# A change to a kernel

A Trainium2 kernel in Tile for eight cores. Each change is traced through the code before it is run; then its result is given, and at the end why.

## The inputs

From the reference program:

~~~python
D_MODEL = 1024
BATCH = 1
SEQ = 2048
DEPTH = 1
GRID_W = 64
D_MIX = 1024
EPS = 1e-6
HG_HEADS = 4
HG_DK = 128
HG_DV = 128
HG_KW = HG_HEADS * HG_DK
HG_VW = HG_HEADS * HG_DV
CHUNK = 64
ATT_HEADS = 8
ATT_KV_HEADS = 2
ATT_DH = 64
ATT_GROUP = ATT_HEADS // ATT_KV_HEADS
ATT_QW = ATT_HEADS * ATT_DH
ATT_KVW = ATT_KV_HEADS * ATT_DH
ROPE_THETA = 10000.0
Q_BLOCK = 128
D_IN = 2 * HG_KW + HG_KW + 2 * HG_VW + ATT_QW + 2 * ATT_KVW
D_FF = -(-8 * D_MODEL // (3 * 256)) * 256
kernel_name = "hybrid_hgrn2_axial_gqa_encoder"
_drawn_inputs = setup_float32
def setup_float32(seed: int = 0) -> dict:
    key = jax.random.key(0)
    ks = jax.random.split(key, 16)
    f32 = jnp.float32
    gain = lambda k, shape: 1.0 + 0.02 * jax.random.normal(k, shape, f32)
    return {
        "x": jax.random.normal(ks[0], (BATCH, SEQ, D_MODEL), f32),
        "norm1_w": gain(ks[1], (DEPTH, D_MODEL)),
        "w_in": jax.random.normal(ks[2], (DEPTH, D_MODEL, D_IN), f32) * D_MODEL ** -0.5,
        "lb_logits": 0.5 * jax.random.normal(ks[3], (2, DEPTH + 1, HG_KW), f32),
        "hg_norm_w": gain(ks[4], (DEPTH, HG_DV)),
        "q_norm_w": gain(ks[5], (DEPTH, ATT_DH)),
        "k_norm_w": gain(ks[6], (DEPTH, ATT_DH)),
        "att_norm_w": gain(ks[7], (DEPTH, ATT_QW)),
        "w_out": jax.random.normal(ks[8], (DEPTH, D_MIX, D_MODEL), f32) * D_MIX ** -0.5,
        "norm2_w": gain(ks[9], (DEPTH, D_MODEL)),
        "w_gate_up": jax.random.normal(ks[10], (DEPTH, D_MODEL, 2 * D_FF), f32) * D_MODEL ** -0.5,
        "w_down": jax.random.normal(ks[11], (DEPTH, D_FF, D_MODEL), f32) * D_FF ** -0.5,
        "final_norm_w": gain(ks[12], (D_MODEL,)),
    }
def setup_float32(seed=0):
    import zlib
    import numpy as np
    out = dict(_drawn_inputs(seed))
    spreads = {}
    factors = {'lb_logits': 3.491,
     'hg_norm_w': 7.853,
     'q_norm_w': 4.456,
     'k_norm_w': 4.398,
     'att_norm_w': 4.717,
     'norm2_w': 4.733,
     'final_norm_w': 2.893}
    for name, (base, spread) in spreads.items():
        noise = np.random.default_rng([zlib.crc32(name.encode()), seed]).standard_normal(out[name].shape)
        drawn = base * np.exp(spread * noise) if base else spread * noise
        out[name] = jnp.asarray(drawn.astype(out[name].dtype))
    for name, factor in factors.items():
        out[name] = (out[name] * factor).astype(out[name].dtype)
    return out
def setup_inputs():
    return {k: jnp.asarray(v).astype(jnp.bfloat16) for k, v in setup_float32(0).items()}
~~~

## The kernel

This version passes the check below.

~~~python
import numpy as np
import concourse.bass as bass
from concourse.libnrt import TRN2_NUM_CORES_PER_NODE, PhysicalAddress
from concourse.replica_groups import get_dma_mask_from_physical, logical_to_physical_core_id
from concourse import mybir
from concourse.kernels.custom_comms.mesh import tile_mesh_allgather_device, tile_mesh_alltoall_device
ACT = mybir.ActivationFunctionType
ALU = mybir.AluOpType
AX = mybir.AxisListType
F32 = mybir.dt.float32
BF = mybir.dt.bfloat16
U8 = mybir.dt.uint8
GROUPS = [list(range(8))]
ROW = ("core_a", "core_b", "hbm")
EPS = 1e-6
def input_shard_spec():
    return {"x": (None, ROW, None)}
def _rope_table():
    t = np.arange(2048)
    freqs = 10000.0 ** (-np.arange(0, 32, 2, dtype=np.float32) / np.float32(32))
    row = (t // 64).astype(np.float32)
    col = (t % 64).astype(np.float32)
    ang = np.concatenate([row[:, None] * freqs, col[:, None] * freqs], axis=-1).astype(np.float32)
    return np.concatenate([np.cos(ang), np.sin(ang)], axis=-1).astype(np.float32)
def _masks():
    s = np.arange(128)[:, None]
    t = np.arange(128)[None, :]
    return np.concatenate([s <= t, s >= t], axis=1).astype(np.uint8)
def kernel(tc, ins, outs):
    nc = tc.nc
    out = outs[0][0]
    x_in = ins["x"][0]
    w_in = ins["w_in"][0].rearrange("(k p) c -> p k c", p=128)
    w_out = ins["w_out"][0].rearrange("(k p) c -> p k c", p=128)
    w_gu = ins["w_gate_up"][0].rearrange("(k p) c -> p k c", p=128)
    w_dn = ins["w_down"][0].rearrange("(k p) c -> p k c", p=128)
    rope_dram = nc.inline_tensor(_rope_table(), name="rope_tab")
    mask_dram = nc.inline_tensor(_masks(), name="mask_tab")
    ident_dram = nc.inline_tensor(np.eye(128, dtype=np.float32).astype(mybir.dt.np(BF)) if hasattr(mybir.dt, "np") else _bf_eye(), name="ident_tab")
    pid = nc.sync.partition_id()
    V, S, G, T, D = nc.vector, nc.scalar, nc.gpsimd, nc.tensor, nc.sync
    def bc(ap, shape):
        return ap.to_broadcast(shape)
    from contextlib import ExitStack
    with ExitStack() as st:
        P = st.enter_context(tc.sbuf_pool(name="persist", bufs=1))
        W = st.enter_context(tc.sbuf_pool(name="wts", bufs=1))
        R = st.enter_context(tc.sbuf_pool(name="rot", bufs=2))
        PS = st.enter_context(tc.psum_pool(name="ps", bufs=2))
        eps_t = P.tile([128, 1], F32, name="eps_t")
        V.memset(eps_t[:], EPS)
        warm = P.tile([128, 1], F32, name="warm")
        S.activation(warm[:], eps_t[:], ACT.Tanh)
        x_sb = P.tile([128, 2, 1024], BF, name="x_sb")
        for t in range(2):
            D.dma_start(out=x_sb[:, t, :], in_=x_in[t * 128:(t + 1) * 128, :])
        n1b = P.tile([128, 1024], BF, name="n1b", tag="bw", bufs=1)
        D.dma_start(out=n1b[:], in_=ins["norm1_w"][0].partition_broadcast(128))
        ident = P.tile([128, 128], BF, name="ident")
        D.dma_start(out=ident[:], in_=ident_dram[:, :])
        prow = P.tile([64, 128], BF, name="prow")
        G.memset(prow[:], 0.0)
        D1 = dict(tag="u8", bufs=11)
        D2 = dict(tag="d2", bufs=11)
        wkv = W.tile([128, 8, 256], BF, name="wkv", **D2)
        D.dma_start(out=wkv[:], in_=w_in[:, :, 3072:3328])
        wsec = {}
        def load_sec(name, c0):
            w = W.tile([128, 8, 512], BF, name="w_" + name, **D1)
            D.dma_start(out=w[:], in_=w_in[:, :, c0:c0 + 512])
            wsec[name] = w
        qkw = P.tile([128, 2, 64], BF, name="qkw")
        D.dma_start(out=qkw[:, 0, :], in_=ins["q_norm_w"][0].partition_broadcast(128))
        D.dma_start(out=qkw[:, 1, :], in_=ins["k_norm_w"][0].partition_broadcast(128))
        rope = P.tile([128, 2, 64], F32, name="rope")
        D.dma_start(out=rope[:], in_=rope_dram[bass.ds(pid * 256, 256), :].rearrange("(t p) c -> p t c", p=128))
        load_sec("ff", 512)
        load_sec("fb", 1024)
        D.dma_start(out=prow[13:29, :], in_=ins["lb_logits"].rearrange("d l (h p) -> (d l h) p", p=128))
        D.dma_start(out=prow[8:12, :], in_=ins["att_norm_w"][0].rearrange("(k p) -> k p", p=128))
        D.dma_start(out=prow[12:13, :], in_=ins["hg_norm_w"][:, :])
        D.dma_start(out=prow[29:37, :], in_=ins["norm2_w"][0].rearrange("(k p) -> k p", p=128))
        load_sec("aq", 2560)
        load_sec("uq", 0)
        load_sec("ug", 2048)
        load_sec("ui", 1536)
        mask = P.tile([128, 2, 128], U8, name="mask")
        D.dma_start(out=mask[:], in_=mask_dram[:, :].rearrange("p (d t) -> p d t", d=2))
        vr = W.tile([128, 2, 1024], BF, name="vr", **D2)
        vi = vr[:, 0, :].rearrange("p (t f) -> p t f", t=2)
        rmask = vr[:, 1, :]
        mS = W.tile([128, 2, 2, 4, 128], BF, name="mS", **D2)
        ones = P.tile([128, 128], BF, name="ones")
        G.memset(ones[:], 1.0)
        nhalf = P.tile([128, 16], F32, name="nhalf")
        G.memset(nhalf[:], -0.5)
        G.memset(mS[:], 0.0)
        G.memset(rmask, 1.0)
        G.memset(rmask.rearrange("p (c t) -> p c t", t=64)[:, :, 0:1], 0.0)
        def rstd_of(dst, ss, n, inv):
            G.tensor_scalar(out=dst, in0=ss, scalar1=inv, scalar2=EPS, op0=ALU.mult, op1=ALU.add)
            G.tensor_tensor(out=dst, in0=dst, in1=nhalf[:, 0:n], op=ALU.pow)
        hT = W.tile([128, 8, 256], BF, name="hT", **D2)
        for t in range(2):
            h = R.tile([128, 1024], BF, name="h", tag="hrow")
            ss = R.tile([128, 1], F32, name="ss1", tag="ss1")
            S.activation(h[:], x_sb[:, t, :], ACT.Square, accum_out=ss[:])
            rs = R.tile([128, 1], F32, name="rs1", tag="rs1")
            rstd_of(rs[:], ss[:], 1, 1.0 / 1024)
            for hf in (slice(0, 512), slice(512, 1024)):
                hlast = V.scalar_tensor_tensor(out=h[:, hf], in0=x_sb[:, t, hf], scalar=rs[:], in1=n1b[:, hf], op0=ALU.mult, op1=ALU.mult)
            hp = PS.tile([128, 8, 128], BF, name="hp", tag="mm")
            for k in range(8):
                T.transpose(hp[:, k, :], h[:, k * 128:(k + 1) * 128], ident[:])
            V.tensor_copy(out=hT[:, 0:4, t * 128:(t + 1) * 128], in_=hp[:, 0:4])
            S.copy(out=hT[:, 4:8, t * 128:(t + 1) * 128], in_=hp[:, 4:8])
        with tc.issue_after(hlast.ins):
            qka = R.tile([128, 2, 64], F32, name="qka", tag="jb", bufs=1)
            V.scalar_tensor_tensor(out=qka[:], in0=qkw[:], scalar=-1.0, in1=qkw[:], op0=ALU.mult, op1=ALU.max)
            qkm = P.tile([128, 2], F32, name="qkm")
            V.tensor_reduce(out=qkm[:], in_=qka[:], op=ALU.max, axis=AX.X)
            shift = P.tile([128, 1], F32, name="shift")
            V.scalar_tensor_tensor(out=shift[:], in0=qkm[:, 0:1], scalar=-4.0, in1=qkm[:, 1:2], op0=ALU.mult, op1=ALU.mult)
            rt = P.tile([128, 2, 2, 4, 32], F32, name="rt")
            for qk in range(2):
                wv = qkw[:, qk, :].rearrange("p (j e) -> p j e", e=2)
                for t in range(2):
                    for kind, (cs, e) in enumerate([(0, 0), (1, 1), (1, 0), (0, 1)]):
                        sc = 0.125 if qk == 0 else 1.0
                        V.scalar_tensor_tensor(out=rt[:, t, qk, kind, :], in0=rope[:, t, cs * 32:cs * 32 + 32], scalar=sc,
                                               in1=wv[:, :, e], op0=ALU.mult, op1=ALU.mult)
        def rope_norm(ps_ap, nh, t, qk, dst_view):
            sqx = W.tile([128, 2, 8, 64], F32, name="sqx", **D2)
            sq = sqx[:, 0]
            S.activation(sq[:, 0:nh, :], ps_ap, ACT.Square)
            ssq = R.tile([128, 8], F32, name="ssq", tag="ssq")
            V.tensor_reduce(out=ssq[:, 0:nh], in_=sq[:, 0:nh, :], op=ALU.add, axis=AX.X)
            rq = R.tile([128, 8], F32, name="rq", tag="rq")
            rstd_of(rq[:, 0:nh], ssq[:, 0:nh], nh, 1.0 / 64)
            xn = sqx[:, 1]
            V.tensor_tensor(out=xn[:, 0:nh, :], in0=ps_ap, in1=bc(rq[:, 0:nh].unsqueeze(2), [128, nh, 64]), op=ALU.mult)
            xv = xn[:, 0:nh, :].rearrange("p h (j e) -> p h j e", e=2)
            tmp = W.tile([128, 4, 8, 32], F32, name="ropetmp", **D2)
            for kind, e in enumerate([0, 1, 0, 1]):
                eng = V if kind < 2 else G
                eng.tensor_tensor(out=tmp[:, kind, 0:nh, :], in0=xv[:, :, :, e],
                                  in1=bc(rt[:, t, qk, kind, :].unsqueeze(1), [128, nh, 32]), op=ALU.mult)
            V.tensor_tensor(out=dst_view[:, :, 0:32], in0=tmp[:, 0, 0:nh, :], in1=tmp[:, 1, 0:nh, :], op=ALU.subtract)
            G.tensor_tensor(out=dst_view[:, :, 32:64], in0=tmp[:, 2, 0:nh, :], in1=tmp[:, 3, 0:nh, :], op=ALU.add)
        kvp = P.tile([128, 772], BF, name="kvp")
        KV = P.tile([128, 8, 772], BF, name="KV")
        vview = kvp[:, 512:772].rearrange("p (t v d) -> p t v d", t=2, v=2)
        G.memset(vview[:, :, :, 64:65], 1.0)
        EG = mybir.EngineType
        man = ExitStack()
        man.enter_context(tc.manual_schedule(engines={EG.PE}))
        kv_ps = PS.tile([128, 2, 256], F32, name="kv_ps", tag="mm")
        for t in range(2):
            for k in range(8):
                T.matmul(kv_ps[:, t, :], lhsT=hT[:, k, t * 128:(t + 1) * 128], rhs=wkv[:, k, :], start=(k == 0), stop=(k == 7))
        def proj_T(name, use):
            ps = PS.tile([128, 4, 256], F32, name="pT_" + name, tag="st")
            for h in range(4):
                for k in range(8):
                    T.matmul(ps[:, h, :], lhsT=wsec[name][:, k, h * 128:(h + 1) * 128], rhs=hT[:, k, :],
                             start=(k == 0), stop=(k == 7))
            for h in (1, 3):
                use(slice((h - 1) * 256, (h + 1) * 256), ps[:, h - 1:h + 1, :].rearrange("p h t -> p (h t)"))
        tg = W.tile([128, 2, 1024], F32, name="tg", **D1)
        gg = W.tile([128, 2, 1032], F32, name="gg", **D1)
        bb = W.tile([128, 2, 1024], F32, name="bb", **D1)
        EE = W.tile([128, 4, 1024], BF, name="EE", **D1)
        qk3 = W.tile([128, 4, 1024], BF, name="qk3", **D1)
        G.memset(gg[:, :, 0:8], 0.0)
        def silu_of(idx):
            svt = W.tile([128, 1024], F32, name="sv", **D2)
            def use(cs, ps):
                sv = svt[:, cs]
                with tc.issue_after(lns[-1].ins):
                    tanhs.append(S.activation(sv, ps, ACT.Tanh, scale=0.5))
                V.scalar_tensor_tensor(out=qk3[:, idx, cs], in0=sv, scalar=1.0, in1=ps, op0=ALU.add, op1=ALU.mult)
            return use
        last = []
        tanhs = []
        def gate_of(d):
            def use(cs, ps):
                last.append(S.activation(tg[:, d, cs], ps, ACT.Tanh, scale=0.5))
            return use
        kzs = []
        for t in range(2):
            ps = kv_ps[:, t, :]
            S.copy(out=vview[:, t, :, 0:64], in_=ps[:, 128:256].rearrange("p (v d) -> p v d", v=2))
            kn = R.tile([128, 2, 64], F32, name="kn", tag="kn", bufs=1)
            rope_norm(ps[:, 0:128].rearrange("p (v d) -> p v d", v=2), 2, t, 1, kn[:])
            kz = R.tile([128, 2, 128], BF, name="kz", tag="kz")
            for v in range(2):
                hi, lo = (slice(0, 64), slice(64, 128)) if v == 0 else (slice(64, 128), slice(0, 64))
                V.tensor_copy(out=kz[:, v, hi], in_=kn[:, v, :])
                V.tensor_tensor(out=kz[:, v, lo], in0=kn[:, v, :], in1=kz[:, v, hi], op=ALU.subtract)
                G.memset(kz[:, v, lo.start:lo.start + 1], 1.0)
            kzs.append(kz)
        pT_ps = PS.tile([128, 64], BF, name="pT_ps", tag="mm")
        T.transpose(pT_ps[:, 0:64], prow[0:64, :], ident[0:64, 0:64])
        pT = P.tile([128, 37], F32, name="pT")
        V.tensor_copy(out=pT[:], in_=pT_ps[:, 0:37])
        n2w = pT[:, 29:37]
        attw = pT[:, 8:12]
        hgw_half = P.tile([128, 1], F32, name="hgw_half")
        V.tensor_scalar(out=hgw_half[:], in0=pT[:, 12:13], scalar1=0.5, scalar2=None, op0=ALU.mult)
        lbv = pT[:, 13:29].rearrange("p (d l h) -> p d l h", d=2, l=2)
        lth = P.tile([128, 2, 4], F32, name="lth")
        V.tensor_tensor(out=lth[:], in0=lbv[:, :, 0, :], in1=lbv[:, :, 1, :], op=ALU.subtract)
        S.activation(lth[:], lth[:], ACT.Tanh, scale=0.5)
        Ac = P.tile([128, 2, 4], F32, name="Ac")
        Bc = P.tile([128, 2, 4], F32, name="Bc")
        nAc = P.tile([128, 2, 4], F32, name="nAc")
        V.tensor_scalar(out=Ac[:], in0=lth[:], scalar1=-0.25, scalar2=0.25, op0=ALU.mult, op1=ALU.add)
        V.tensor_scalar(out=Bc[:], in0=lth[:], scalar1=0.25, scalar2=0.75, op0=ALU.mult, op1=ALU.add)
        V.tensor_scalar(out=nAc[:], in0=lth[:], scalar1=0.25, scalar2=-0.25, op0=ALU.mult, op1=ALU.add)
        proj_T("ff", gate_of(0))
        proj_T("fb", gate_of(1))
        lns = []
        for d in range(2):
            for h in range(4):
                hs = slice(h * 256, (h + 1) * 256)
                with tc.issue_after(last[-1].ins):
                    lns.append(S.activation(gg[:, d, 8 + h * 256:8 + (h + 1) * 256], tg[:, d, hs], ACT.Ln,
                                            bias=Bc[:, d, h:h + 1], scale=Ac[:, d, h:h + 1]))
                G.tensor_scalar(out=qk3[:, 1 + d, hs], in0=tg[:, d, hs], scalar1=nAc[:, d, h:h + 1],
                                scalar2=Ac[:, d, h:h + 1], op0=ALU.mult, op1=ALU.add)
        for t in range(2):
            kT_ps = PS.tile([128, 2, 128], BF, name="kT_ps", tag="mm")
            for v in range(2):
                T.transpose(kT_ps[:, v, :], kzs[t][:, v, :], ident[:])
            kv_done = S.copy(out=kvp[:, 0:512].rearrange("p (v c) -> p v c", v=2)[:, :, t * 128:(t + 1) * 128], in_=kT_ps[:])
        with tc.collective(replica_groups=GROUPS, shared_outs=[KV[:]], sems=1) as cc:
            inc = cc.remote_dma_broadcast_einops(KV[:], kvp[:], remote_sem=cc.sems[0], repeat="R p f -> S p R f")
            kv_sent = cc.last_trigger
            cc.wait_inc(cc.sems[0], inc, acquire=[KV[:]])
        def after(dma, inst):
            tc.add_manual_dep(dma.ins, inst.ins.name, mybir.DependencyInfo(mybir.DependencyClass.Sync, mybir.DependencyReason.DATA),
                              reason="weights behind the exchange")
        q_ps = []
        for t in range(2):
            ps = PS.tile([128, 512], F32, name="q_ps", tag="pv" if t == 0 else "mm")
            for k in range(8):
                T.matmul(ps[:], lhsT=hT[:, k, t * 128:(t + 1) * 128], rhs=wsec["aq"][:, k, :], start=(k == 0), stop=(k == 7))
            q_ps.append(ps)
        qz = {}
        qzA = P.tile([128, 2, 2, 4, 128], BF, name="qzA")
        qns = []
        def q_rows(t):
            qn = W.tile([128, 8, 2, 64], BF, name="qn", **D2)
            rope_norm(q_ps[t][:].rearrange("p (h d) -> p h d", d=64), 8, t, 0, qn[:, :, 0, :])
            with tc.issue_after(kv_sent.ins):
                G.tensor_copy(out=qn[:, :, 1, :], in_=qn[:, :, 0, :])
                G.memset(qn[:, 0:4, 1, 0:1], 0.0)
                G.memset(qn[:, 4:8, 0, 0:1], 0.0)
            qns.append(qn)
        q_rows(0)
        q1s = R.tile([128, 512], F32, name="q1s", tag="hrow")
        S.copy(out=q1s[:], in_=q_ps[1][:])
        q_ps[1] = q1s
        def q_T(t):
            for v in range(2):
                qT_ps = PS.tile([128, 4, 128], BF, name="qT_ps", tag="mm" if t == 0 else "pv")
                for g in range(4):
                    T.transpose(qT_ps[:, g, :], qns[t][:, v * 4 + g, :, :].rearrange("p v d -> p (v d)"), ident[:])
                z = qzA[:, t, v]
                V.tensor_copy(out=z, in_=qT_ps[:])
                qz[t, v] = z
        qin = W.tile([128, 2, 1024], BF, name="qin", **D2)
        kin = W.tile([128, 2, 1024], BF, name="kin", **D2)
        qx = W.tile([128, 2, 1024], BF, name="qx", **D2)
        kE = W.tile([128, 2, 1024], BF, name="kE", **D2)
        kp = W.tile([128, 2, 1024], BF, name="kp", **D2)
        qs = W.tile([128, 2, 512], BF, name="qs", **D2)
        V.tensor_tensor_scan(out=bb[:, 0, :], data0=rmask, data1=gg[:, 0, 8:1032], initial=0.0, op0=ALU.mult, op1=ALU.add)
        V.tensor_tensor_scan(out=bb[:, 1, :], data0=gg[:, 1, 7:1031], data1=rmask, initial=0.0, op0=ALU.add, op1=ALU.mult)
        b4 = bb[:].rearrange("p d (h c t) -> p d h c t", h=4, c=4)
        g4 = gg[:, 1, 8:1032].rearrange("p (h c t) -> p h c t", h=4, c=4)
        ref = P.tile([128, 2, 4, 4], F32, name="ref")
        tot = P.tile([128, 2, 4, 4], F32, name="tot")
        dif = P.tile([128, 2, 4, 4], F32, name="dif")
        V.tensor_copy(out=ref[:, 0], in_=b4[:, 0, :, :, 31])
        V.tensor_copy(out=tot[:, 0], in_=b4[:, 0, :, :, 63])
        V.tensor_copy(out=ref[:, 1], in_=b4[:, 1, :, :, 32])
        V.tensor_tensor(out=tot[:, 1], in0=b4[:, 1, :, :, 63], in1=g4[:, :, :, 63], op=ALU.add)
        for d in range(2):
            bv = bb[:, d, :].rearrange("p (hc t) -> p hc t", t=64)
            V.tensor_tensor(out=bv, in0=bv, in1=bc(ref[:, d].rearrange("p h c -> p (h c)").unsqueeze(2), [128, 16, 64]),
                            op=ALU.subtract)
            S.activation(EE[:, 2 * d + 1, :], bb[:, d, :], ACT.Exp, scale=(-1.0 if d == 0 else 1.0))
        V.tensor_tensor(out=dif[:], in0=tot[:], in1=ref[:], op=ALU.subtract)
        sca = P.tile([128, 2, 2, 4, 4], F32, name="sca")
        scb = P.tile([128, 2, 4, 6], F32, name="scb")
        V.memset(scb[:], 0.0)
        pairs = P.tile([128, 2, 4, 4], F32, name="pairs")
        G.memset(pairs[:], 0.0)
        for d in range(2):
            fi, se, t2 = d, 1 - d, 1 - d
            lr = (dif if d == 0 else ref)[:, d].rearrange("p h (t i) -> p h t i", i=2)
            br = (ref if d == 0 else dif)[:, d].rearrange("p h (t i) -> p h t i", i=2)
            to = tot[:, d].rearrange("p h (t i) -> p h t i", i=2)
            kEl = sca[:, 0, d].rearrange("p h (t i) -> p h t i", i=2)
            qxl = sca[:, 1, d].rearrange("p h (t i) -> p h t i", i=2)
            V.tensor_tensor(out=kEl[:, :, :, fi], in0=lr[:, :, :, fi], in1=to[:, :, :, se], op=ALU.add)
            V.tensor_copy(out=kEl[:, :, :, se], in_=lr[:, :, :, se])
            G.tensor_tensor(out=pairs[:, d].rearrange("p h (t i) -> p h t i", i=2)[:, :, :, fi], in0=lr[:, :, :, fi], in1=br[:, :, :, se], op=ALU.add)
            G.tensor_copy(out=qxl[:, :, :, fi], in_=br[:, :, :, fi])
            G.tensor_tensor(out=qxl[:, :, :, se], in0=br[:, :, :, se], in1=to[:, :, :, fi], op=ALU.add)
            G.tensor_copy(out=scb[:, d, :, 2:4], in_=qxl[:, :, t2, :])
            G.tensor_tensor(out=scb[:, d, :, 4:5], in0=to[:, :, t2, 0:1], in1=to[:, :, t2, 1:2], op=ALU.add)
            G.tensor_tensor(out=scb[:, d, :, 5:6], in0=to[:, :, 1 - t2, 0:1], in1=to[:, :, 1 - t2, 1:2], op=ALU.add)
            G.tensor_tensor(out=qxl[:, :, t2, :], in0=qxl[:, :, t2, :], in1=bc(scb[:, d, :, 5:6], [128, 4, 2]), op=ALU.add)
            G.tensor_tensor(out=scb[:, d, :, 5:6], in0=scb[:, d, :, 4:5], in1=scb[:, d, :, 5:6], op=ALU.add)
        for i in range(2):
            S.activation(sca[:, i], sca[:, i], ACT.Exp)
        S.activation(scb[:], scb[:], ACT.Exp)
        S.activation(pairs[:], pairs[:], ACT.Exp)
        kEs = []
        def ck(ap):
            return ap.rearrange("p (hc t) -> p hc t", t=64)
        def per_chunk(ap):
            return bc(ap.rearrange("p h c -> p (h c)").unsqueeze(2), [128, 16, 64])
        for d in range(2):
            V.tensor_tensor(out=kin[:, d, :], in0=qk3[:, 1 + d, :], in1=EE[:, 2 * d + 1, :], op=ALU.mult)
            kE_ = (V if d == 0 else G).tensor_tensor(out=ck(kE[:, d, :]), in0=ck(kin[:, d, :]), in1=per_chunk(sca[:, 0, d]), op=ALU.mult)
            kEs.append(kE_)
        proj_T("uq", silu_of(0))
        proj_T("ug", silu_of(3))
        for t in range(2):
            ps = PS.tile([128, 512], F32, name="i_ps", tag="pv")
            for k in range(8):
                T.matmul(ps[:], lhsT=hT[:, k, t * 128:(t + 1) * 128], rhs=wsec["ui"][:, k, :], start=(k == 0), stop=(k == 7))
            S.copy(out=vi[:, t, :], in_=ps[:])
        q_T(0)
        man.close()
        kT = W.tile([128, 2, 2, 4, 128], BF, name="kT", **D2)
        for d in range(2):
            S.activation(EE[:, 2 * d, :], bb[:, d, :], ACT.Exp, scale=(1.0 if d == 0 else -1.0))
            for t in range(2):
                ps = PS.tile([128, 4, 128], BF, name="kinT", tag="pv")
                for h in range(4):
                    T.transpose(ps[:, h, :], kE[:, d, h * 256 + t * 128:h * 256 + (t + 1) * 128], ident[:])
                (S.copy if d == 0 else V.tensor_copy)(out=kT[:, d, t], in_=ps[:])
        T0b = W.tile([128, 2, 4, 128], BF, name="T0b", **D2)
        snd = W.tile([128, 8, 66], F32, name="snd", **D2)
        rcx = W.tile([128, 10, 66], F32, name="rcx", **D2)
        snd4 = snd[:].bitcast(BF)[:, :, 0:128].rearrange("p (h f) (d v) -> p d h f v", f=2, d=2)
        sndd = snd[:, :, 64:66].rearrange("p (h f) d -> p d h f", f=2)
        oS = W.tile([128, 1024], F32, name="oS", **D2)
        for d in range(2):
            ct = []
            for t in (d, 1 - d):
                ps = PS.tile([128, 4, 128], F32, name="ctr", tag="pv")
                for h in range(4):
                    T.matmul(ps[:, h, :], lhsT=kT[:, d, t, h, :], rhs=vi[:, t, h * 128:(h + 1) * 128],
                             start=(h == 0), stop=True, skip_group_check=True)
                ct.append(ps)
            V.tensor_copy(out=T0b[:, d], in_=ct[0][:])
            cs = oS[:, d * 512:(d + 1) * 512].rearrange("p (h v) -> p h v", h=4)
            V.tensor_tensor(out=cs, in0=T0b[:, d], in1=bc(scb[:, d, :, 4:5], [128, 4, 128]), op=ALU.mult)
            V.tensor_tensor(out=snd4[:, d], in0=ct[1][:].rearrange("p h (f v) -> p h f v", f=2),
                            in1=cs.rearrange("p h (f v) -> p h f v", f=2), op=ALU.add)
            V.tensor_copy(out=sndd[:, d], in_=bc(scb[:, d, :, 5:6], [128, 4, 2]))
        tile_mesh_alltoall_device(tc, rcx[:, 1:9, :], snd[:], replica_groups=GROUPS)
        for d in range(2):
            fi, se, t2 = d, 1 - d, 1 - d
            V.tensor_tensor(out=qin[:, d, :], in0=qk3[:, 0, :], in1=EE[:, 2 * d, :], op=ALU.mult)
            qv_ = qin[:, d, :].rearrange("p (h t i s) -> p h t i s", t=2, i=2, s=64)
            G.tensor_tensor(out=ck(kp[:, d, :]), in0=ck(kin[:, d, :]), in1=per_chunk(pairs[:, d]), op=ALU.mult)
            for t in range(2):
                ps = PS.tile([128, 4, 128], F32, name="sc_ps", tag="pv")
                for i, kk in ((fi, kin), (se, kp)):
                    for h in range(4):
                        T.matmul(ps[:, h, i * 64:i * 64 + 64], lhsT=kk[:, d, h * 256 + t * 128:h * 256 + (t + 1) * 128],
                                 rhs=qv_[:, h, t, i, :], start=True, stop=True)
                V.copy_predicated(out=mS[:, d, t], mask=bc(mask[:, d, :].unsqueeze(1), [128, 4, 128]), data=ps[:])
        with tc.issue_after(kEs[1].ins):
            q_rows(1)
        for d in range(2):
            t2 = 1 - d
            qv_ = qin[:, d, :].rearrange("p (h t i s) -> p h t i s", t=2, i=2, s=64)
            for i in range(2):
                G.tensor_tensor(out=qs[:, d, :].rearrange("p (h i s) -> p h i s", i=2, s=64)[:, :, i, :], in0=qv_[:, :, t2, i, :],
                                in1=bc(scb[:, d, :, 2 + i:3 + i], [128, 4, 64]), op=ALU.mult)
        def intra():
            for hp_ in range(2):
                oT = PS.tile([128, 2, 256], F32, name="oT", tag="pv")
                first = True
                for i in range(2):
                    h = hp_ * 2 + i
                    for d in range(2):
                        t2 = 1 - d
                        for t in range(2):
                            T.matmul(oT[:, i, t * 128:(t + 1) * 128], lhsT=vi[:, t, h * 128:(h + 1) * 128], rhs=mS[:, d, t, h, :],
                                     start=first, stop=False, skip_group_check=True)
                            first = False
                        T.matmul(oT[:, i, t2 * 128:t2 * 128 + 128], lhsT=T0b[:, d, h, :], rhs=qs[:, d, h * 128:(h + 1) * 128],
                                 start=False, stop=(d == 1), skip_group_check=True)
                    if i == 0:
                        yield
                V.tensor_copy(out=oS[:, hp_ * 512:hp_ * 512 + 512], in_=oT[:].rearrange("p h t -> p (h t)"))
                yield
        for d in range(2):
            G.tensor_tensor(out=ck(qx[:, d, :]), in0=ck(qin[:, d, :]), in1=per_chunk(sca[:, 1, d]), op=ALU.mult)
        pvS = [P.tile([128, 2, 4, 65], F32, name=f"pvS{t}") for t in range(2)]
        def pass2(t, bias, tag):
            pv = []
            pts = {}
            def scores(kt):
                s, hh = kt // 2, kt % 2
                sp = PS.tile([128, 2, 512], F32, name="sT", tag="st")
                for v in range(2):
                    T.matmul(sp[:, v], lhsT=KV[:, s, v * 256 + hh * 128:v * 256 + (hh + 1) * 128],
                             rhs=qz[t, v].rearrange("p g q -> p (g q)"), start=True, stop=True)
                pt = R.tile([128, 2, 4, 128], BF, name="pt", tag="pt", bufs=4)
                S.activation(pt[:].rearrange("p v g q -> p (v g q)"), sp[:].rearrange("p v f -> p (v f)"), ACT.Exp, bias=bias)
                pts[kt] = pt
            def values(kt):
                s, hh = kt // 2, kt % 2
                if kt == 0:
                    pv.extend(PS.tile([128, 4, 65], F32, name="pv", tag=tag) for _ in range(2))
                for v in range(2):
                    for g in range(4):
                        T.matmul(pv[v][:, g, :], lhsT=pts[kt][:, v, g, :],
                                 rhs=KV[:, s, 512 + hh * 130 + v * 65:512 + hh * 130 + (v + 1) * 65],
                                 start=(kt == 0 and g == 0), stop=(kt == 15), skip_group_check=True)
            scores(0)
            yield
            scores(1)
            yield
            for kt in range(2, 16):
                scores(kt)
                values(kt - 2)
                yield
            values(14)
            yield
            values(15)
            for v in range(2):
                V.tensor_copy(out=pvS[t][:, v], in_=pv[v][:])
        def redo():
            q0 = qzA[:, 0]
            acc = pvS[0]
            kvs = R.tile([128, 1024], BF, name="kvs", tag="hrow")
            mxr = R.tile([128, 2, 4], F32, name="mxr", tag="mx")
            m1 = R.tile([128, 2, 4], F32, name="m1", tag="mx")
            nm = R.tile([128, 2, 4], BF, name="nm", tag="nm", bufs=1)
            with tc.For_i(0, 2, 1) as t:
                V.tensor_copy(out=qzA[:, 0:1], in_=qzA[:, bass.ds(t, 1)])
                V.memset(mxr[:], -3e38)
                with tc.For_i(0, 8, 1) as s:
                    V.tensor_copy(out=kvs[:, 0:772].unsqueeze(1), in_=KV[:, bass.ds(s, 1), :])
                    for v in range(2):
                        s1 = PS.tile([128, 2, 512], F32, name="s1", tag="st")
                        s1v = s1[:].rearrange("p a (b k) -> p (a b) k", b=2)
                        for g in range(4):
                            T.matmul(s1v[:, g], lhsT=q0[:, v, g, :], rhs=kvs[:, v * 256:v * 256 + 256], start=True, stop=True)
                        V.tensor_reduce(out=m1[:, v], in_=s1v, op=ALU.max, axis=AX.X)
                    V.tensor_tensor(out=mxr[:], in0=mxr[:], in1=m1[:], op=ALU.max)
                V.tensor_scalar(out=nm[:], in0=mxr[:], scalar1=-1.0, scalar2=None, op0=ALU.mult)
                for v in range(2):
                    mp = PS.tile([128, 4, 128], F32, name="mp", tag="pv")
                    for g in range(4):
                        T.matmul(mp[:, g, :], lhsT=bc(nm[:, v, g:g + 1], [128, 128]), rhs=ident[:], start=True, stop=True)
                    r = 64 if v == 0 else 0
                    S.copy(out=qzA[r:r + 1, 0, v], in_=mp[r:r + 1, :, :])
                V.memset(acc[:], 0.0)
                with tc.For_i(0, 8, 1) as s:
                    V.tensor_copy(out=kvs[:, 0:772].unsqueeze(1), in_=KV[:, bass.ds(s, 1), :])
                    pv = [PS.tile([128, 4, 65], F32, name="pv", tag="pv") for _ in range(2)]
                    for hh in range(2):
                        sp = PS.tile([128, 2, 512], F32, name="sT", tag="st")
                        for v in range(2):
                            T.matmul(sp[:, v], lhsT=kvs[:, v * 256 + hh * 128:v * 256 + (hh + 1) * 128],
                                     rhs=q0[:, v].rearrange("p g q -> p (g q)"), start=True, stop=True)
                        pt = R.tile([128, 2, 4, 128], BF, name="pt", tag="pt", bufs=4)
                        S.activation(pt[:].rearrange("p v g q -> p (v g q)"), sp[:].rearrange("p v f -> p (v f)"), ACT.Exp)
                        for v in range(2):
                            for g in range(4):
                                T.matmul(pv[v][:, g, :], lhsT=pt[:, v, g, :],
                                         rhs=kvs[:, 512 + hh * 130 + v * 65:512 + hh * 130 + (v + 1) * 65],
                                         start=(hh == 0 and g == 0), stop=(hh == 1), skip_group_check=True)
                    for v in range(2):
                        V.tensor_tensor(out=acc[:, v], in0=acc[:, v], in1=pv[v][:], op=ALU.add)
                run(att_out(0, mixT[:, bass.ds(t, 1), 4:8, :]))
        def safe():
            ok = R.tile([128, 2, 8], BF, name="ok", tag="ok", bufs=1)
            le = R.tile([128, 2, 8], BF, name="le", tag="le", bufs=1)
            for t in range(2):
                l = pvS[t][:].rearrange("p v g d -> p (v g) d")[:, :, 64]
                V.tensor_scalar(out=le[:, t], in0=l, scalar1=1e30, scalar2=None, op0=ALU.is_le)
                V.scalar_tensor_tensor(out=ok[:, t], in0=l, scalar=1e-30, in1=le[:, t], op0=ALU.is_ge, op1=ALU.mult)
            cnt = PS.tile([1, 16], F32, name="cnt", tag="pv")
            T.matmul(cnt[:], lhsT=ones[:, 0:1], rhs=ok[:].rearrange("p t h -> p (t h)"), start=True, stop=True)
            low = R.tile([1, 1], F32, name="low", tag="low", bufs=1)
            V.tensor_reduce(out=low[:], in_=cnt[:], op=ALU.min, axis=AX.X)
            flag = R.tile([1, 1], mybir.dt.int32, name="flag", tag="flag", bufs=1)
            V.tensor_scalar(out=flag[:], in0=low[:], scalar1=127.5, scalar2=None, op0=ALU.is_gt)
            return flag
        def att_out(t, to=None):
            pv = [pvS[t][:, v] for v in range(2)]
            rl = R.tile([128, 2, 4, 1], F32, name="rl", tag="rl")
            for v in range(2):
                V.reciprocal(out=rl[:, v], in_=pv[v][:, :, 64:65])
                V.tensor_tensor(out=pv[v][:, :, 0:64], in0=pv[v][:, :, 0:64], in1=bc(rl[:, v], [128, 4, 64]), op=ALU.mult)
            of = pvS[t][:].rearrange("p v g d -> p (v g) d")[:, :, 0:64]
            jk = R.tile([128, 8, 64], BF, name="jk", tag="jb", bufs=1)
            ss = R.tile([128, 1], F32, name="ssa", tag="ssa")
            V.scalar_tensor_tensor(out=jk[:], in0=of, scalar=1.0, in1=of, op0=ALU.mult, op1=ALU.mult, accum_out=ss[:])
            rs = R.tile([128, 1], F32, name="rsa", tag="rsa")
            rstd_of(rs[:], ss[:], 1, 1.0 / 512)
            yield
            ob = R.tile([128, 512], BF, name="ob", tag="ob", bufs=1)
            V.tensor_scalar(out=ob[:].rearrange("p (h d) -> p h d", d=64), in0=of, scalar1=rs[:], scalar2=None, op0=ALU.mult)
            yield
            yield
            ps = PS.tile([128, 4, 128], BF, name="oTp", tag="pv")
            for j in range(4):
                T.transpose(ps[:, j, :], ob[:, j * 128:(j + 1) * 128], ident[:])
            V.tensor_tensor(out=mixT[:, t:t + 1, 4:8, :] if to is None else to, in0=ps[:].unsqueeze(1), in1=bc(attw.unsqueeze(2), [128, 4, 128]).unsqueeze(1), op=ALU.mult)
            yield
        def run(*streams):
            live = list(streams)
            while live:
                for g in list(live):
                    if next(g, live) is live:
                        live.remove(g)
        p2 = pass2(0, shift[:], "mm")
        for _ in range(9):
            next(p2)
        rcb = rcx[:].bitcast(BF)
        stb = W.tile([128, 8, 2, 64], BF, name="stb", **D2)
        st32 = W.tile([128, 2, 8, 64], F32, name="st32", **D2)
        man = ExitStack()
        man.enter_context(tc.manual_schedule(engines={EG.DVE, EG.PE, EG.Activation}))
        if True:
            V.memset(st32[:, 0, 0, :], 0.0)
            V.memset(st32[:, 1, 7, :], 0.0)
            for i in range(7):
                r = 7 - i
                V.scalar_tensor_tensor(out=st32[:, 0, i + 1, :], in0=st32[:, 0, i, :], scalar=rcx[:, i + 1, 64:65],
                                       in1=rcb[:, i + 1, 0:64], op0=ALU.mult, op1=ALU.add)
                V.scalar_tensor_tensor(out=st32[:, 1, r - 1, :], in0=st32[:, 1, r, :], scalar=rcx[:, r + 1, 65:66],
                                       in1=rcb[:, r + 1, 64:128], op0=ALU.mult, op1=ALU.add)
            V.tensor_copy(out=stb[:], in_=st32[:].rearrange("p d r v -> p r d v"))
        Sst = W.tile([128, 8, 2, 64], BF, name="Sst", **D2)
        if True:
            tile_mesh_alltoall_device(tc, Sst[:].rearrange("p r d v -> p r (d v)"), stb[:].rearrange("p r d v -> p r (d v)"),
                                      replica_groups=GROUPS)
        Sv = W.tile([128, 2, 4, 128], BF, name="Sv", **D2)
        mixT = P.tile([128, 2, 8, 128], BF, name="mixT")
        oF = W.tile([128, 1024], F32, name="oF", **D2)
        osq = W.tile([128, 1024], BF, name="osq", **D2)
        hgw_q = P.tile([128, 1], F32, name="hgw_q")
        V.tensor_scalar(out=hgw_q[:], in0=hgw_half[:], scalar1=0.5, scalar2=None, op0=ALU.mult)
        arrived = []
        def hg_out():
            arrived.append(V.tensor_copy(out=Sv[:, 0].rearrange("p h (f v) -> p h f v", f=2),
                          in_=Sst[:, :, 0, :].rearrange("p (h f) v -> p h f v", f=2)))
            G.tensor_copy(out=Sv[:, 1].rearrange("p h (f v) -> p h f v", f=2),
                          in_=Sst[:, :, 1, :].rearrange("p (h f) v -> p h f v", f=2))
            yield
            cs2 = [slice(0, 512), slice(512, 1024)]
            oX = [PS.tile([128, 2, 256], F32, name="oX", tag="pv") for _ in range(2)]
            for hp_ in range(2):
                for i in range(2):
                    h = hp_ * 2 + i
                    for d in range(2):
                        T.matmul(oX[hp_][:, i, :], lhsT=Sv[:, d, h], rhs=qx[:, d, h * 256:(h + 1) * 256], start=(d == 0), stop=(d == 1))
            yield
            for hp_ in range(2):
                V.tensor_tensor(out=oF[:, cs2[hp_]], in0=oX[hp_][:].rearrange("p h t -> p (h t)"), in1=oS[:, cs2[hp_]], op=ALU.add)
            for hp_ in range(2):
                V.scalar_tensor_tensor(out=osq[:, cs2[hp_]], in0=oF[:, cs2[hp_]], scalar=0.25 / 128, in1=oF[:, cs2[hp_]], op0=ALU.mult, op1=ALU.mult)
            yield
            ssp = PS.tile([128, 8], F32, name="ssp", tag="pv")
            for j in range(8):
                T.matmul(ssp[:, j:j + 1], lhsT=osq[:, j * 128:(j + 1) * 128], rhs=ones[:, 0:1], start=(j == 0), stop=(j == 7), skip_group_check=True)
            ssh = R.tile([128, 8], F32, name="ssh", tag="ssq")
            V.tensor_copy(out=ssh[:], in_=ssp[:])
            G.tensor_scalar(out=ssh[:], in0=ssh[:], scalar1=EPS, scalar2=None, op0=ALU.add)
            rsh = R.tile([128, 8], BF, name="rsh", tag="rsh", bufs=1)
            G.tensor_tensor(out=rsh[:], in0=ssh[:], in1=nhalf[:, 0:8], op=ALU.pow)
            yield
            for hp_ in range(2):
                V.scalar_tensor_tensor(out=oF[:, cs2[hp_]], in0=oF[:, cs2[hp_]], scalar=hgw_q[:], in1=qk3[:, 3, cs2[hp_]], op0=ALU.mult, op1=ALU.mult)
            yield
            for hp_ in range(2):
                rn = PS.tile([128, 4, 128], F32, name="rn", tag="pv")
                for j in range(4):
                    T.matmul(rn[:, j, :], lhsT=bc(rsh[:, hp_ * 4 + j:hp_ * 4 + j + 1], [128, 128]), rhs=ident[:], start=True, stop=True)
                V.tensor_tensor(out=mixT[:, :, 2 * hp_:2 * hp_ + 2, :].rearrange("p t h s -> p h t s"),
                                in0=oF[:, cs2[hp_]].rearrange("p (h t s) -> p h t s", h=2, t=2),
                                in1=rn[:].rearrange("p (h t) s -> p h t s", t=2), op=ALU.mult)
            yield
        fnw = P.tile([128, 1024], BF, name="fnw", tag="bw", bufs=1)
        D.dma_start(out=fnw[:], in_=ins["final_norm_w"][:].partition_broadcast(128))
        wo = []
        for half in range(2):
            w = W.tile([128, 8, 512], BF, name="wo", **D1)
            after(D.dma_start(out=w[:], in_=w_out[:, :, half * 512:(half + 1) * 512]), kv_done)
            wo.append(w)
        gu = {}
        def load_gu(c, behind=None):
            w = W.tile([128, 8, 2, 256], BF, name="gu", **D1)
            for j in range(2):
                dma = D.dma_start(out=w[:, :, j, :], in_=w_gu[:, :, j * 2816 + c * 256:j * 2816 + (c + 1) * 256])
                if behind is not None:
                    after(dma, behind)
            gu[c] = w
        for c in range(4):
            load_gu(c)
        x1 = {}
        h2T = {}
        h2rows = {}
        for t in range(2):
            x1[t] = P.tile([128, 1024], F32, name=f"x1_{t}")
            h2T[t] = P.tile([128, 8, 128], BF, name=f"h2T_{t}")
        def outproj(t, tag):
            x1t = x1[t]
            h = R.tile([128, 1024], BF, name="h2", tag="hrow")
            ss2 = R.tile([128, 2], F32, name="ss2", tag="ssf")
            for half in range(2):
                hs = slice(half * 512, (half + 1) * 512)
                ps = PS.tile([128, 512], F32, name="op", tag=tag)
                for k in range(8):
                    T.matmul(ps[:], lhsT=mixT[:, t, k, :], rhs=wo[half][:, k, :], start=(k == 0), stop=(k == 7))
                    if k % 4 == 3:
                        yield
                V.tensor_tensor(out=x1t[:, hs], in0=ps[:], in1=x_sb[:, t, hs], op=ALU.add)
                V.scalar_tensor_tensor(out=h[:, hs], in0=x1t[:, hs], scalar=1.0, in1=x1t[:, hs], op0=ALU.mult, op1=ALU.mult, accum_out=ss2[:, half:half + 1])
            ss = R.tile([128, 1], F32, name="ss2s", tag="ss1")
            V.tensor_tensor(out=ss[:], in0=ss2[:, 0:1], in1=ss2[:, 1:2], op=ALU.add)
            rs = R.tile([128, 1], F32, name="rs2", tag="rs1")
            rstd_of(rs[:], ss[:], 1, 1.0 / 1024)
            yield
            V.tensor_scalar(out=h[:], in0=x1t[:], scalar1=rs[:], scalar2=None, op0=ALU.mult)
            h2rows[t] = h
            yield
        def h2_T(t, tag):
            h = h2rows[t]
            hp = PS.tile([128, 8, 128], BF, name="h2p", tag=tag)
            for k in range(8):
                T.transpose(hp[:, k, :], h[:, k * 128:(k + 1) * 128], ident[:])
            for ks in (slice(0, 4), slice(4, 8)):
                V.tensor_tensor(out=h2T[t][:, ks], in0=hp[:, ks], in1=bc(n2w[:, ks].unsqueeze(2), [128, 4, 128]), op=ALU.mult)
        acts = {}
        fall = {}
        def gate_up(t, chunks):
            if t not in acts:
                acts[t] = R.tile([128, 22, 128], BF, name="act", tag="act", bufs=1)
            for c in chunks:
                gu_act(t, c, gu_mm(t, c, PS.tile([128, 2, 2, 128], F32, name="gu_ps", tag="mm" if c % 2 == 1 - t and (t == 1 or c > 1) or (t == 0 and c == 2) else "pv")))
        def gu_mm(t, c, ps, js=(0, 1)):
            for j in js:
                for f in range(2):
                    for k in range(8):
                        T.matmul(ps[:, j, f, :], lhsT=gu[c][:, k, j, f * 128:(f + 1) * 128], rhs=h2T[t][:, k, :],
                                 start=(k == 0), stop=(k == 7))
            return ps
        def gu_rows(c):
            ps = PS.tile([128, 512], F32, name="gu_row", tag="mm")
            for k in range(8):
                T.matmul(ps[:].rearrange("p (j f) -> p j f", j=2), lhsT=h2T[0][:, k, :], rhs=gu[c][:, k], start=(k == 0), stop=(k == 7))
            th = R.tile([128, 256], F32, name="th", tag="th")
            S.activation(th[:], ps[:, 0:256], ACT.Tanh, scale=0.5)
            sg = R.tile([128, 256], F32, name="sg", tag="sg")
            V.scalar_tensor_tensor(out=sg[:], in0=th[:], scalar=1.0, in1=ps[:, 0:256], op0=ALU.add, op1=ALU.mult)
            ar = R.tile([128, 256], BF, name="ar", tag="ob", bufs=1)
            V.tensor_tensor(out=ar[:], in0=sg[:], in1=ps[:, 256:512], op=ALU.mult)
            tp = PS.tile([128, 2, 128], BF, name="tp", tag="pv")
            for f in range(2):
                T.transpose(tp[:, f, :], ar[:, f * 128:(f + 1) * 128], ident[:])
            V.tensor_copy(out=acts[0][:, 2 * c:2 * c + 2, :], in_=tp[:])
        def gu_act(t, c, ps):
            th = R.tile([128, 2, 128], F32, name="th", tag="th")
            S.activation(th[:], ps[:, 0], ACT.Tanh, scale=0.5)
            sg = R.tile([128, 2, 128], F32, name="sg", tag="sg")
            V.scalar_tensor_tensor(out=sg[:], in0=th[:], scalar=1.0, in1=ps[:, 0], op0=ALU.add, op1=ALU.mult)
            V.tensor_tensor(out=acts[t][:, 2 * c:2 * c + 2, :], in0=sg[:], in1=ps[:, 1], op=ALU.mult)
        def down(t, between=None):
            act = acts[t]
            x2 = x1[t]
            ss2 = R.tile([128, 3], F32, name="ssf", tag="ssf3", bufs=1)
            parts = [slice(0, 512), slice(512, 1024)] if t == 0 else [slice(0, 512), slice(512, 896), slice(896, 1024)]
            fin = R.tile([128, 1024], BF, name="fin", tag="hrow")
            ss = R.tile([128, 1], F32, name="ss3", tag="ss1")
            for n, hs in enumerate(parts):
                w = hs.stop - hs.start
                ps = PS.tile([128, 512], F32, name="dn_ps", tag="mm")
                for i in range(22):
                    f = (i + 4 * t) % 22
                    T.matmul(ps[:, 0:w], lhsT=act[:, f, :], rhs=dn[f // 2][:, f % 2, hs], start=(i == 0), stop=(i == 21))
                if n == 0 and between:
                    between()
                V.scalar_tensor_tensor(out=x2[:, hs], in0=ps[:, 0:w], scalar=0.5, in1=x1[t][:, hs], op0=ALU.mult, op1=ALU.add)
                junk = R.tile([128, 512], BF, name="junk3", tag="jb", bufs=1)
                S.activation(junk[:, 0:w], x2[:, hs], ACT.Square, accum_out=ss2[:, n:n + 1])
                if n < len(parts) - 1:
                    G.tensor_scalar(out=ss[:], in0=ss2[:, n:n + 1], scalar1=1.0 / 1024, scalar2=EPS if n == 0 else ss[:], op0=ALU.mult, op1=ALU.add)
                if t == 1 and n == 0:
                    V.tensor_tensor(out=x2[:, hs], in0=x2[:, hs], in1=fnw[:, hs], op=ALU.mult)
            ov = out.rearrange("(r t p) f -> t p r f", t=2, p=128)
            fall[t] = [W.tile([128, 8, 512], BF, name="fall", **D1) for _ in range(2)]
            rs = R.tile([128, 1], F32, name="rs3", tag="rs1")
            last_ = len(parts) - 1
            G.tensor_scalar(out=rs[:], in0=ss2[:, last_:last_ + 1], scalar1=1.0 / 1024, scalar2=ss[:], op0=ALU.mult, op1=ALU.add)
            G.tensor_tensor(out=rs[:], in0=rs[:], in1=nhalf[:, 0:1], op=ALU.pow)
            with tc.collective(replica_groups=GROUPS, shared_outs=[f[:] for f in fall[t]], sems=2 + t) as cc:
                if t == 0:
                    for half, hs in enumerate(parts):
                        V.scalar_tensor_tensor(out=fin[:, hs], in0=x2[:, hs], scalar=rs[:], in1=fnw[:, hs], op0=ALU.mult, op1=ALU.mult)
                        cc.remote_dma_broadcast_einops(fall[t][half][:], fin[:, hs], remote_sem=cc.sems[half], repeat="R p f -> S p R f")
                    for half in range(2):
                        cc.wait_inc(cc.sems[half], 16, acquire=[fall[t][half][:]])
                else:
                    V.scalar_tensor_tensor(out=fin[:, 512:1024], in0=x2[:, 512:1024], scalar=rs[:], in1=fnw[:, 512:1024], op0=ALU.mult, op1=ALU.mult)
                    sends = [(slice(0, 256), fall[t][0][:, :, 0:256]), (slice(256, 512), fall[t][0][:, :, 256:512]),
                             (slice(512, 1024), fall[t][1][:])]
                    for hs, _ in sends[0:2]:
                        S.activation(fin[:, hs], x2[:, hs], ACT.Copy, scale=rs[:])
                    for arm in tc.SwitchCoreId([mybir.EngineType.Pool, mybir.EngineType.SP], n=TRN2_NUM_CORES_PER_NODE):
                        rank = arm.logical % 8
                        chip = [PhysicalAddress.from_phys(logical_to_physical_core_id(arm.logical - rank + r, arm.node_id_4)) for r in range(8)]
                        masks = [get_dma_mask_from_physical(c.phys, chip[0].phys) for c in chip]
                        for n, (hs, to) in enumerate(sends):
                            cc.remote_dma(to[:, rank], fin[:, hs], remote_sem=cc.sems[n], pid=chip[0].pnc,
                                          routing_id=chip[0].rid, dma_engine_mask=masks[rank])
                        if rank == 0:
                            for n, (hs, to) in enumerate(sends):
                                cc.wait_inc(cc.sems[n], sum(m.bit_count() for m in masks), acquire=[to])
                                D.dma_start(out=ov[t][:, :, hs], in_=to)
            if t == 0:
                for half in range(2):
                    D.dma_start(out=ov[t][:, :, half * 512:(half + 1) * 512], in_=fall[t][half][:])
        hg = hg_out()
        p2b = pass2(1, shift[:], "mm")
        def both():
            for _ in range(7):
                next(p2)
                yield
            next(p2b)
            next(p2)
            yield
            next(p2b)
            next(p2, None)
            yield
            yield from p2b
        def middle():
            q_T(1)
            yield from intra()
            ao = att_out(0)
            for i in range(6):
                if i >= 4:
                    next(ao)
                next(hg)
                yield
            yield from ao
            yield from outproj(0, "pv")
            yield
            h2_T(0, "pv")
            yield
            yield
            yield
            gu0.append(PS.tile([128, 2, 2, 128], F32, name="gu_ps", tag="pv"))
            for j in range(2):
                gu_mm(0, 0, gu0[0], (j,))
                yield
        gu0 = []
        run(both(), middle())
        flag = safe()
        man.close()
        for c in range(4, 11):
            load_gu(c, arrived[0] if c < 9 else None)
        dn = []
        for c in range(11):
            w = W.tile([128, 2, 1024], BF, name="dn", **D2)
            D.dma_start(out=w[:], in_=w_dn[:, 2 * c:2 * c + 2, :])
            dn.append(w)
        ao = att_out(1)
        next(ao)
        next(ao)
        engines = mybir.ALL_ENGINES
        ok = nc.values_load(flag[:], engines=engines, min_val=0, max_val=1)
        gate_up(0, [])
        gu_act(0, 0, gu0[0])
        gate_up(0, [1])
        run(ao)
        gate_up(0, [2])
        gu3 = gu_mm(0, 3, PS.tile([128, 2, 2, 128], F32, name="gu_ps", tag="mm"))
        with tc.If(ok == 0, preferred_fallthrough_block=True):
            redo()
            run(outproj(0, "pv"))
            h2_T(0, "pv")
            for c in range(3):
                gu_rows(c)
            gu_mm(0, 3, gu3)
        gu_act(0, 3, gu3)
        run(outproj(1, "pv"))
        gate_up(0, range(4, 11))
        down(0, lambda: h2_T(1, "pv"))
        load_gu(0)
        load_gu(1)
        gate_up(1, [2, 3, 4, 5, 6, 7, 8, 9, 10, 0, 1])
        down(1)
def _bf_eye():
    import ml_dtypes
    return np.eye(128).astype(ml_dtypes.bfloat16)
~~~

## The check

Each version is built for the chip and then run in the instruction-level simulator with its race detector on. The run must end, and the outputs must be finite and agree with the reference within bounds. A version can fail by a data race, a semaphore race, a deadlock, NaN or inf, wrong values, a read of memory that it has not written, or a refusal by the build. The simulator fills memory that was never written with NaN and refuses most reads of bytes that still belong to an earlier tile. Tile gives a tile its slot at its first write; tiles of one tag take their slots in the order in which the code first writes them, while other ready work may be reordered; a deadlock over slots is found when the kernel is built. The race detector takes semaphore waits and drains, with what follows from them, as order. Queue order serves between TensorE's matmuls and transposes, except in the row-tile case below; on another engine it does not order a compute instruction's write after an earlier compute instruction's read, whatever the distance. It also counts as data races, when nothing orders them, two engines on one PSUM bank and 32-partition quadrant, reads included; two matmuls from different row tiles of one tiling mode into one bank and quadrant; and two Pool instructions in which different Q7 cores both read or both write the same 16 partitions, the cores being counted from each operand's start partition. A wait on an engine's compute instruction covers its earlier compute instructions. Most reads of SBUF or PSUM bytes last written under another tensor's name are refused, padding included.

## Change 1, to the kernel above

~~~diff
--- before.py
+++ after.py
@@ -377,8 +377,6 @@
                         T.matmul(ps[:, h, i * 64:i * 64 + 64], lhsT=kk[:, d, h * 256 + t * 128:h * 256 + (t + 1) * 128],
                                  rhs=qv_[:, h, t, i, :], start=True, stop=True)
                 V.copy_predicated(out=mS[:, d, t], mask=bc(mask[:, d, :].unsqueeze(1), [128, 4, 128]), data=ps[:])
-        with tc.issue_after(kEs[1].ins):
-            q_rows(1)
         for d in range(2):
             t2 = 1 - d
             qv_ = qin[:, d, :].rearrange("p (h t i s) -> p h t i s", t=2, i=2, s=64)
@@ -405,6 +403,8 @@
                 yield
         for d in range(2):
             G.tensor_tensor(out=ck(qx[:, d, :]), in0=ck(qin[:, d, :]), in1=per_chunk(sca[:, 1, d]), op=ALU.mult)
+        with tc.issue_after(kEs[1].ins):
+            q_rows(1)
         pvS = [P.tile([128, 2, 4, 65], F32, name=f"pvS{t}") for t in range(2)]
         def pass2(t, bias, tag):
             pv = []
@@ -749,10 +749,11 @@
             yield
             yield from p2b
         def middle():
-            q_T(1)
             yield from intra()
             ao = att_out(0)
             for i in range(6):
+                if i == 0:
+                    q_T(1)
                 if i >= 4:
                     next(ao)
                 next(hg)
~~~

### Trace

1. Hunks in order.
 - Hunk 1 removes `q_rows(1)` (under `issue_after(kEs[1].ins)`) ahead of the `qs` loop.
 - Hunk 2 puts it back after the `qx` loop. It touches `sqx`, `ropetmp` and `qn` (tag `d2`, 11 slots), `ssq`, `rq`, and reads `q1s` (`hrow`).
 - Hunk 3 moves `q_T(1)` from the head of `middle()` to trip `i == 0` of the loop after `intra()`. It touches two `qT_ps` tiles (tag `pv`, 2 bufs), `qzA[:, 1]` and the Python dict `qz`.

2. Does the reordered code read a Python name too early? `q_T(1)` reads `qns[1]`, which `q_rows` appends while the body is traced, long before `run(both(), middle())`. `pass2(1)` reads `qz[t, v]` on its first `next`. `both()` steps `p2` in rounds 1 to 7 and calls `next(p2b)` in round 8. `intra()` yields twice for each `hp_`, so `middle()` spends rounds 1 to 4 there. Round 5 resumes it, ends the generator, makes `ao` and enters `i == 0`, where `q_T(1)` sets `qz[1, 0]` and `qz[1, 1]`. Round 5 precedes round 8, so there is no missing key, and the `V.tensor_copy(out=z, ...)` writes are traced ahead of the score matmuls. Tile orders that RAW.

3. Do the rounds of the other streams shift? `q_T` contains no yield, so the count of `middle()` is unchanged. `p2` has 17 yields: nine are taken beforehand, seven in rounds 1 to 7, and the 17th in round 8. Round 9 runs `values(15)` and writes `pvS[0]`. `next(ao)` first runs at `i == 4`, which is round 9, after `both()` in that round. `att_out(0)` still reads a traced write.

4. PSUM tag `pv`: previously the order was qT, qT, oT, oT, oX, oX; now it is oT, oT, qT, qT, oX, oX. The first `qT_ps` needs the slot of the first `oT`, freed by its copy into `oS` (round 2). The second needs the later `oT`, freed by its copy in round 4. Both copies precede the `q_T` copies in the manual DVE order. oX comes at `i == 1` and needs the two `z` copies, which DVE has ahead of the `arrived` copy of `Sv`. PE order agrees: intra matmuls, transposes, oX. No cycle arises. Each tile has its own bank, and `p2` keeps using `mm` and `st`.

5. The `d2` first-write order near the move was `qin, kp, sqx, ropetmp, qn, qs, qx`; it is now `qin, kp, qs, qx, sqx, ropetmp, qn`. Can the 11 slots close a cycle? After `kp`, the holders are mS, vr, kin, T0b, oS, snd, rcx, qin, kp: nine, with kE freed by the `kinT` transposes and kT by the `ctr` matmuls. `hT`, both `sv` tiles and the first `qn` end by their projections, by `qk3`, and by `q_T(0)`. qs and qx make eleven.

6. `sqx`, `ropetmp` and `qn` then need three slots. kin and kp end with the `sc_ps` matmuls, snd ends with the first alltoall's sends, and qin ends when qs, qx and those matmuls are done. None of these ends waits for `q_rows(1)`: qs reads qin and scb, qx reads qin and sca, and the scores use `pv` and mS. Four releases serve three requests.

7. Next come st32, stb and Sst. The holders are mS, vr, T0b, oS, rcx, qs, qx, qn, which is eight once sqx and ropetmp end; three more make eleven, even before rcx and st32 are released. Sv, written after `q_T(1)` in round 5, finds qn's slot and those that `intra()` ended. The longer life of `qn` therefore blocks nothing.

8. Does any tile lose its order? The moved GpSimd work, `qn[:, :, 1, :]` and its two one-column memsets included, reads SBUF only, and its memsets follow the copy through dependencies Tile tracks. `q_ps[1]` is the SBUF tile `q1s`; the next `hrow` tile is `h2`, written much later, after the rope work has read it. The multiplications keep their operands, so the values are identical. The same-engine waits that the Trainium skill's Vector page requires for read-after-write are still Tile's to generate.

9. Weighing: the riskiest new access is the first p2b score matmul on `qz[1, v]`, closed by round 5 coming before round 8. Next is the reordered `d2` ring, closed by four releases for three requests. No fault remains, so the forecast is that the version passes.

Verdict before the run: it passes the check (chance of passing: 90 in 100).

### Result

The version passed the check.

## Why change 1 passed

A near version deadlocked:

~~~text
concourse.bass_interp.DeadlockException: Deadlock detected!
Tile qT_ps_1035 (needed by I-1036, InstMatmult from kernel.py::268) is waiting for a slot of tag 'pv' of pool 'ps' (bufs=2); all of that tag's slots are held by oX_1012, oX_1013.
Tile gu_1427 (needed by I-1428, InstDMACopy from kernel.py::609) is waiting for a slot of tag 'u8' of pool 'wts' (bufs=11); all of that tag's slots are held by gu_1415, gu_1418, gu_1421, gu_1424, gu_888, gu_891, gu_894, gu_897, qk3_243, wo_884, wo_886.
If the tiles on a line above must be live at the same time, raise bufs= for their tag or give some of them another tag.
[cut]
~~~

From that version to this one:

~~~diff
--- before.py
+++ after.py
@@ -753,5 +753,5 @@
             ao = att_out(0)
             for i in range(6):
-                if i == 2:
+                if i == 0:
                     q_T(1)
                 if i >= 4:
~~~

The move could most easily have broken in the tag `pv`, which has two slots, while PE and DVE run under `manual_schedule`, in written order. With `if i == 0:` the code writes `q_T(1)` right after `intra()`. The two slots then belong to the `oT` tiles, and their releasing reads, `V.tensor_copy(out=oS[:, hp_ * 512:...` for each `hp_`, are already ahead on DVE. The two `qT_ps` tiles take those slots, their `z` copies follow, and only trip `i == 1` writes the `oX` pair. Every release is queued before the request that needs it.

The near version had `if i == 2:`. Trip 1 had already made both `oX` tiles, and their only release, `V.tensor_tensor(out=oF[:, cs2[hp_]], in0=oX[hp_]...`, is issued by the `next(hg)` of trip 2, after `q_T(1)`. The `z` copy thus stands before the `oF` adds on DVE. It waits for the transpose, the transpose for a slot, and the slot for the adds. The message names this: `qT_ps_1035` waits while `oX_1012` and `oX_1013` hold both slots. The waiting `gu_1427` is likely a consequence.

The deciding rule is slot order within a tag plus fixed DVE order. It comes from the check's text, the code and the message.

On a chip. No chip run of this version is shown, and a pass in the simulator leaves that open.

The trace in hindsight. The forecast was right. Step 4 decided it: it listed the `pv` order oT, oT, qT, qT, oX, oX and placed both `oS` copies ahead of the `z` copies on DVE. The recount agrees: `p2` has 17 yields, nine taken early and seven in rounds 1 to 7; `q_T(1)` is in round 5, `p2b` starts in round 8, and `d2` holds nine tiles before qs and qx make eleven. The pass settles the doubts over the `d2` ring in steps 5 to 7 for the build. Step 9 named the `qz` read and the `d2` ring as the risks and left out the `pv` order, which the near run shows to be the sensitive place.

To carry over. When a PSUM tile's first write is moved among generator streams under a manual engine order, list which tiles hold the tag's slots at the new place and, for as many slots as the new tiles need, check that the holder's last read is already queued ahead of the new tile's reader.
